# Two-layer network of attention and recurrent mixers with gated feed-forward parts

A Trainium2 kernel in Tile, and a series of changes to it. Each change is traced through the code, then its result is given.

The kernel takes 512 tokens of width 1024 through feed-forward phases and two kinds of mixer phases, which combine several attention and recurrence branches. `split_w` loads weight blocks into `wst` and splits each into an F32R pair, and `lin` and `lin_tok` sum three TensorE products per block into PSUM. ScalarE and VectorE evacuate PSUM and do the norms, softmaxes, gates and scans; GpSimd takes a small share. In the mixers the branches are generators that are woven together, with yields as clock steps and flags such as `done` as conditions, and this fixes the code order. PSUM is eight banks, each a tag with one slot, and every SBUF tag has a fixed number of slots; a slot passes to the next tile of its tag in code order, after all accesses of the earlier tile.

## The inputs

The reference program's inputs, by name, type and shape:

~~~text
x: float32 [1, 512, 1024]
w_in: float32 [2, 1024, 3788]
dn_conv: float32 [2, 4, 1536]
dn_a_log: float32 [2, 4]
dn_dt_bias: float32 [2, 4]
dn_norm: float32 [2, 128]
hg_lb: float32 [2, 256]
hg_norm: float32 [2, 64]
w_out: float32 [2, 1024, 1024]
g_mix_pre: float32 [2, 1024]
g_mix_post: float32 [2, 1024]
g_ffn_pre: float32 [2, 1024]
g_ffn_post: float32 [2, 1024]
ffn_w_up: float32 [2, 1024, 5632]
ffn_conv: float32 [2, 3, 5632]
ffn_w_down: float32 [2, 2816, 1024]
c_2: float32 [1, 1024]
w_ada_2: float32 [2, 1024, 9216]
b_ada_2: float32 [2, 9216]
g_norm_2: float32 [2, 3, 1024]
w_ffn_up_2: float32 [2, 2, 1024, 5632]
w_ffn_down_2: float32 [2, 2, 2816, 1024]
w_in_2: float32 [2, 1024, 2564]
b_fgate_2: float32 [2, 4]
conv_w_2: float32 [2, 4, 512]
conv_b_2: float32 [2, 512]
w_rgate_2: float32 [2, 8, 64, 64]
b_rgate_2: float32 [2, 512]
w_igate_2: float32 [2, 8, 64, 64]
b_igate_2: float32 [2, 512]
lru_lambda_2: float32 [2, 512]
g_qk_2: float32 [2, 2, 64]
g_mix_out_2: float32 [2, 1024]
w_out_2: float32 [2, 1024, 1024]
~~~

## The kernel

This version passes the check below. Parts that the changes do not touch are left out, as marked.

~~~python
from contextlib import ExitStack, contextmanager
import numpy as np
import concourse.bass as bass
import concourse.tile as tile
from concourse import mybir
F32 = mybir.dt.float32
F32R = mybir.dt.float32r
I32 = mybir.dt.int32
AF = mybir.ActivationFunctionType
ALU = mybir.AluOpType
AX = mybir.AxisListType
PSUM = bass.MemoryType.PSUM
MUL, ADD, SUB, MAX, MIN = ALU.mult, ALU.add, ALU.subtract, ALU.max, ALU.min
D, S, FF = 1024, 512, 2816
KD = D // 128
NF = FF // 128
NEG = -1.0e30
EPS = 1.0e-6
WBLK = 8
ALL = slice(0, 512)
HALVES = (slice(0, 256), slice(256, 512))
C1 = {}
# ... lines 23 to 37 left out
TOKC = 332
# ... lines 39 to 57 left out
WPRI = 100000
TOPC, HGC = 2.4, 0.34
FXC, SBC = 2.97, 0.28
CLK2 = {"F": 7.0, "S": 32.0, "U": 93.0}
ROWC = 0.58
FIL = 8.59
UNC, FBC = 2.09, 1.0
TK0, TK1 = ("mm", "mm", "tp", "tp"), ("tp", "tp", "cx", "mm")
ADU, ADD1, ADD2 = 1, 2, 3
STC = 6.27
HPRI, HLAG, MLAG, SQL = 0, 2.25, 1.63, 6.79
RLAG = 2.0
ATC = 2.14
M1B = dict(mm=2, dn=3, sc=1, cx=2)
SCB = ("sc", "sc")
DOB = "sc"
TOPO = (1, 2, 3)
ATB = ("dn", "dn", "cx")
HFF = ([(f"g{d}", 1) for d in range(8)], [(f"g{d}", 1, 1) for d in range(8, 12)])
CLK = {"A": 10.94, "B": 55.01, "C": 60.87, "G": 117.0, "D": 49.46}
def build(tc, a, out, layers=(0, 1), blocks=(1, 2), parts=None, dbg=None):
    nc = tc.nc
    reader = {}
    class Reads:
        def __init__(self, eng):
            self.eng = eng
        def __getattr__(self, name):
            f = getattr(self.eng, name)
            def call(*args, **kw):
                i = f(*args, **kw)
                for x in (*args, *kw.values()):
                    if getattr(x, "space", None) == PSUM:
                        reader[x.tensor.tag] = i.ins.name
                return i
            return call
    V, A, PE, G = Reads(nc.vector), Reads(nc.scalar), nc.tensor, nc.gpsimd
    es = ExitStack()
    ent = es.enter_context
    pers = ent(tc.tile_pool(name="pers", bufs=1))
    wp = ent(tc.tile_pool(name="wp", bufs=2))
    hp = ent(tc.tile_pool(name="hp", bufs=1))
    xp = ent(tc.tile_pool(name="xp", bufs=1))
    sm = ent(tc.tile_pool(name="sm", bufs=2))
    rowp = ent(tc.tile_pool(name="rowp", bufs=1))
    psum = ent(tc.tile_pool(name="psum", bufs=1, space=PSUM, reuse_waits="tile"))
    drp = ent(tc.tile_pool(name="drp", bufs=1, space=bass.MemoryType.DRAM))
    def tt(o, x, y, op):
        return V.tensor_tensor(o, x, y, op=op)
    def ts(o, x, s1, op0, s2=None, op1=None):
        if op1 is None:
            return V.tensor_scalar(o, x, s1, None, op0=op0)
        return V.tensor_scalar(o, x, s1, s2, op0=op0, op1=op1)
    def stt(o, x, s, y, op0, op1):
        return V.scalar_tensor_tensor(o, x, s, y, op0=op0, op1=op1)
    def act(o, x, f, **kw):
        return A.activation(o, x, f, **kw)
    def mm(o, l, r, start=True, stop=True, **kw):
        return PE.matmul(o, l, r, start=start, stop=stop, **kw)
    def bc(x, n):
        return x.unsqueeze(len(x.shape)).to_broadcast([*x.shape, n])
    def dump(name, ap):
        if dbg is not None and name in dbg:
            nc.sync.dma_start(dbg[name], ap)
    state = {"x": "dram"}
    @contextmanager
    def phase(name, **banks):
        with tc.tile_pool(name=name, bufs=2, reuse_waits="tile") as R:
# ... lines 125 to 128 left out
    def bank(b, name):
        return psum.tile([128, 512], F32, tag=f"b{b}", name=name)
    def pst(tag="cx", name="ps"):
        turn = state["banks"][tag]
        turn.append(turn.pop(0))
        return bank(turn[-1], name)
    def pbig():
        state["turn"].append(state["turn"].pop(0))
        return bank(state["turn"][-1], "psl")
# ... lines 138 to 145 left out
    ident = pers.tile([128, 128], F32, name="ident")
    ones = pers.tile([128, 1], F32, name="ones")
    V.memset(ones, 1.0)
    eps = pers.tile([128, 1], F32, name="eps")
    V.memset(eps, EPS)
    col = {}
    for b, n in ((1, N1C), (2, N2C)):
        for l in layers:
            t = pers.tile([128, n], F32, name=f"col{b}{l}")
# ... lines 155 to 160 left out
    def c1(l, n, i=0, w=1):
        return col[1, l][:, C1[n] + i:C1[n] + i + w]
    def c2(l, n, i=0, w=1):
        return col[2, l][:, C2[n] + i:C2[n] + i + w]
    def split_w(src, shape_n, tiles=None, ahead=WPRI):
        with tc.high_priority(offset=WPRI):
            st = wp.tile([128, WBLK * 128], F32, name="wst", bufs=3)
            nc.sync.dma_start(st[:, :shape_n].rearrange("p (k c) -> p k c", k=src.shape[1]), src)
        with tc.high_priority(offset=ahead):
            hi, lo = tiles or [wp.tile([128, WBLK * 128], F32R, name=n, bufs=2) for n in ("whi", "wlo")]
            act(hi[:, :shape_n], st[:, :shape_n], AF.Copy)
            V.tensor_tensor(lo[:, :shape_n], st[:, :shape_n], hi[:, :shape_n].bitcast(F32), op=SUB)
        return hi, lo
    def lin(ps, blocks_, xs, order=None):
        n = sum(kt for _, kt, _ in blocks_)
        i = 0
        for k0, kt, src in blocks_:
            hi, lo = src if isinstance(src, tuple) else split_w(src, kt * 128)
            for q in order or range(kt):
                xh, xl = xs[k0 + q]
                w1, w2 = hi[:, q * 128:(q + 1) * 128], lo[:, q * 128:(q + 1) * 128]
                mm(ps, w1, xh, start=i == 0, stop=False)
                mm(ps, w1, xl, start=False, stop=False)
                mm(ps, w2, xh, start=False, stop=i == n - 1)
                i += 1
        return ps
    def lin_tok(pss, src, c0, c1_, width, xs):
        n = c1_ - c0
        kb = (WBLK * 128) // n
        for k0 in range(0, KD, kb):
            kt = min(kb, KD - k0)
            hi, lo = split_w(src[:, k0:k0 + kt, c0:c1_], kt * n)
            for j in range(4):
                t = slice(j * 128, (j + 1) * 128)
                for q in range(kt):
                    k = k0 + q
                    xh, xl = xs[k]
                    w1, w2 = hi[:, q * n:(q + 1) * n], lo[:, q * n:(q + 1) * n]
                    o = pss[j][:, :n]
                    mm(o, xh[:, t], w1, start=k == 0, stop=False)
                    mm(o, xl[:, t], w1, start=False, stop=False)
                    mm(o, xh[:, t], w2, start=False, stop=k == KD - 1)
    H = [hp.tile([128, 2, 512], F32R, name=f"h{d}") for d in range(KD)]
    X = xp.tile([128, KD, 512], F32, name="x")
    def new_h(d):
        return H[d][:, 0], H[d][:, 1]
    def split(hl, x, cols=slice(None)):
        act(hl[0][:, cols], x, AF.Copy)
        tt(hl[1][:, cols], x, hl[0][:, cols].bitcast(F32), SUB)
    class Sum:
        def __init__(self, pool, tags):
            self.pool, self.tags, self.acc, self.seen = pool, tags, None, set()
        def slot(self, c=ALL):
            (tag, bufs), (tag2, bufs2) = self.tags
            if self.acc is None:
                self.acc = self.pool.tile([128, 512], F32, tag=tag, name="sum", bufs=bufs)
# ... lines 217 to 221 left out
            self.q = self.pool.tile([128, 512], F32, tag=tag2, name="sq", bufs=bufs2)
            return self.q[:, c]
        def put(self, c=ALL, eng=V):
            if not self.first:
                eng.tensor_tensor(self.acc[:, c], self.acc[:, c], self.q[:, c], op=ADD)
# ... lines 227 to 232 left out
    def rstd(v):
        n = v.shape[1]
        r = sm.tile([128, 4], F32, name="nr")
        act(r[:, :n], v, AF.Sqrt, scale=1.0 / D, bias=eps)
        r2 = sm.tile([128, 4], F32, name="nr2")
# ... lines 238 to 246 left out
    def new_row(name):
        return rowp.tile([128, 512], F32, name=name)
    def rsqrt(v, n):
        t = sm.tile([128, 32], I32, name="rqi")
        y = sm.tile([128, 32], F32, name="rqy")
        w = sm.tile([128, 32], F32, name="rqw")
# ... lines 253 to 260 left out
    def blocks_up(w, nt):
        return [(0, KD, w[nt])]
    def blocks_down(w, nt):
        return [(k0, kt, w[nt][:, k0:k0 + kt]) for k0, kt in ((0, 8), (8, 7), (15, 7))]
    def make_h(nxt, d, x, row, pool, tags, c=ALL):
# ... lines 266 to 273 left out
        t = pool.tile([128, 512], F32, tag=tags[-1][0], name="ht", bufs=tags[-1][1])[:, c]
# ... lines 275 to 282 left out
    def warm(x=ones):
        dummy = sm.tile([128, 1], F32, name="dummy")
        act(dummy, x[:, :1], AF.Sqrt)
    def leave1(pool, l, full, tail, mgs, xs, tags, hts, nxt):
# ... lines 287 to 303 left out
        new = state["xx"] = sm.tile([128, 4], F32, name="xx")
# ... lines 305 to 330 left out
    class Mixed:
        def __init__(self, pool, l, mgs, part, tags):
            self.pool, self.l, self.mgs, self.part, self.tags = pool, l, mgs, part, tags
            self.yy = Sum(pool, tags[0])
# ... lines 335 to 342 left out
        def finish(self, xs, nxt, hws):
            pool, mgs = self.pool, self.mgs
            warm()
            row, rbrow = new_row("row"), new_row("rb")
            new = state["xx"] = sm.tile([128, 4], F32, name="xx")
            def update(i):
                c = HALVES[i]
                row_of(rstd(self.yy.cols(pst(name="psn"), 0, c)), rbrow, c)
                yield 2.0
                for d in range(KD):
                    (V if d % 2 else G).tensor_tensor(mgs[i][d], mgs[i][d], rbrow[:, c], op=MUL)
                    tt(xs[d][:, c], xs[d][:, c], mgs[i][d], ADD)
                    if nxt is None:
                        nc.sync.dma_start(out[:, d, c], xs[d][:, c])
                    else:
                        make_h(nxt, d, xs[d], row, pool, (), c)
                    yield 1.0
            def squares(i):
                c = HALVES[i]
                xx = Sum(pool, self.tags[1 + i])
                for d in range(KD):
                    act(xx.slot(c), xs[d][:, c], AF.Square)
                    xx.put(c)
                V.tensor_copy(new[:, 2 * i:2 * i + 2], xx.cols(pst(name="psn"), 0, c))
                yield 1.0
                row_of(rstd(new[:, 2 * i:2 * i + 2]), row, c)
            turn_from(0)
            weave((0.0, self.products(1)), (0.1, update(0)))
            head = Head(nxt, hws)
            head.weights(2, HPRI)
            weave((0.0, head.some(0)), (0.1, update(1)), (8.0, head.some(1)), (MLAG, head.some(0, 2)))
            weave((0.0, head.some(1, 2)), (0.1, squares(0)), (SQL, squares(1)))
            state["head"] = head.pss
            return xs, [new_h(d) for d in range(KD)], row
    def turn_from(n):
        state["turn"] = [(n + i) % 8 for i in range(8)]
    def overlap(ds, part, take, rows, update, nxt, hws, early=False, lag=ROWC, half=0):
        head = Head(nxt, hws) if early else None
        def tail(i):
            for d in ds:
                ps = yield from part(d, HALVES[i])
                take(d, ps, HALVES[i])
# ... lines 385 to 393 left out
    def heads(pool, tags):
        tiles = [None] * (4 - sum(n for _, _, n in tags) // 2)
        each = [t[:, i] for tag, bufs, n in tags
                for t in [pool.tile([128, n, WBLK * 128], F32R, tag=tag, name="hw", bufs=bufs)] for i in range(n)]
        return tiles + [each[i:i + 2] for i in range(0, len(each), 2)]
    class Head:
        def __init__(self, nxt, tiles):
            self.srcs = self.pss = None
            if nxt is None:
                return
            k, l = nxt[:2]
            if k in ("f1", "f2"):
                w = a["w_up1"][l] if k == "f1" else a["w_up2"][l, nxt[2] // 2]
                srcs = [w[n] for n in (0, NF, 1, NF + 1)]
            else:
                w, n0 = (a["w1t"][l], QI0) if k == "m1" else (a["w2t"][l], FX0)
                srcs = [w[n0 + n] for n in range(4)]
            self.srcs, self.tiles, self.parts = srcs, tiles, {}
            self.weights(0)
            self.pss = [bank(b, "psl") for b in range(4)]
        def weights(self, t, ahead=WPRI):
            for n in (t, t + 1) if self.srcs else ():
                self.parts[n] = split_w(self.srcs[n], KD * 128, self.tiles[n], ahead)
# ... lines 417 to 427 left out
    class Leave2:
        def __init__(self, pool, l, j, xs, tags, hts, nxt):
            self.pool, self.l, self.j, self.xs, self.hts, self.nxt = pool, l, j, xs, hts, nxt
            self.xx, self.row = Sum(pool, tags), new_row("row")
# ... lines 432 to 445 left out
        def update(self, i):
            for d in range(KD if self.nxt else 0):
                make_h(self.nxt, d, self.xs[d], self.row, self.pool, self.hts[0], HALVES[i])
                yield 1.0
        def end(self, ds, part, early=False, half=0):
            overlap(ds, part, self.take, self.rows, self.update, self.nxt, heads(self.pool, self.hts[1]), early, half=half)
            return self.xs, [new_h(d) for d in range(KD)], self.row
    def twice(w):
        held = {}
        def blocks(d, c):
            if c == HALVES[0] or d < KD - 2:
                held[d] = split_w(w[d], KD * 128)
            return [(0, KD, held[d])]
# ... lines 459 to 476 left out
    def ffn1(l, xs, hs, rb, nxt):
        with phase(f"f1_{l}", mm=6, cx=2) as R:
# ... lines 479 to 481 left out
            for j in range(NF):
# ... lines 483 to 485 left out
                for nt, ps in up_pair(wu, j, hs):
                    u = R.tile([128, 512], F32, name="fu")
                    tt(u, ps, rb, MUL)
                    c = R.tile([128, 512], F32, name="fc")
# ... lines 490 to 495 left out
                g = R.tile([128, 2, 512], F32R, name=f"g{j}", bufs=1)
                split((g[:, 0], g[:, 1]), y[0])
                gs.append((g[:, 0], g[:, 1]))
            mgs = [R.tile([128, 512], F32, tag=t, name="mg", bufs=2) for t in ("fu", "fu", "fc", "fc")]
            mgs += [R.tile([128, 512], F32, name=f"mg{d}", bufs=1) for d in range(4, KD)]
            def down(d):
                ps = lin(pbig(), blocks_down(wd, d), gs)
                ada_some(ADD1, row, 1)
                return ps
# ... lines 505 to 507 left out
    def held3(pool=None):
# ... lines 509 to 511 left out
        return pairs[:3], (None, None, pairs[3])
    def up_pair(w, j, hs):
        for i, nt in enumerate((j, NF + j)):
            yield nt, lin(pbig(), blocks_up(w, nt), hs) if j > 1 else state["head"][2 * j + i]
    def mix1(l, xs, hs, rb, nxt):
        with phase(f"m1_{l}", **M1B) as R:
            return mix1_in(l, xs, hs, nxt, R)
    def mix1_in(l, xs, hs, nxt, R):
        KC = R.tile([128, _K1.shape[1]], F32, name="k1c", bufs=1)
# ... lines 521 to 528 left out
        def rep8(m, n=8):
            return m.unsqueeze(1).to_broadcast([128, n, 64])
        if state["x"] == "sbuf":
            xd = drp.tile([128, KD, 512], F32, name=f"xd{l}")
# ... lines 533 to 537 left out
        def proj(nt):
            return lin(pst("mm", "psl"), blocks_up(wt, nt), hs)
        N1 = R.tile([128, 4, TOKC], F32, name="n1", bufs=1)
        def tokens():
            pss = [pst(t, "pst") for t in ("mm", "mm", "cx", "dn")]
            lin_tok(pss, a["w1n"][l], 0, TOKC, TOKC, hs)
            for j in range(4):
                act(N1[:, j], pss[j][:, :TOKC], AF.Copy)
        om = [None] * 8
        def out_tile(k):
            if om[k] is None:
                om[k] = new_h(k)
            return om[k]
        sa = {}
        def dsa_index():
            qi = [R.tile([128, 512], F32, name=f"qi{t}", bufs=1) for t in range(2)]
            for q, ps in zip(qi, state["head"]):
                act(q, ps, AF.Copy)
            kk = R.tile([128, 512], F32, name="kk", bufs=1)
            act(kk, state["head"][2], AF.Copy)
            ks = R.tile([128, 512], F32, name="ks", bufs=1)
# ... lines 559 to 561 left out
        def dsa_scores():
            wis = R.tile([128, 4, 4], F32, name="wis", bufs=1)
            ts(wis, N1[:, :, 328:332], 0.0625, MUL)
            for blk in TOPO:
                n = 128 * (blk + 1)
                w = R.tile([128, n], F32, name=f"sc{blk}", bufs=1)
                for t in range(2):
                    pss = pair(sa["qi"][t], blk, sa["ki"], n, "cx")
                    for h, ps in zip((2 * t, 2 * t + 1), pss):
                        r = R.tile([128, 512], F32, name="dt", bufs=2)
# ... lines 572 to 581 left out
        def dsa_top():
            for blk in TOPO:
                w = sa["w", blk]
                for _ in range(16):
                    m8 = sm.tile([128, 8], F32, name="m8")
# ... lines 587 to 591 left out
        def dsa_q():
            sa["q"] = []
            for t in range(2):
                q = R.tile([128, 512], F32, tag=f"qi{t}", name=f"bq{t}", bufs=1)
# ... lines 596 to 598 left out
        def dsa_attend(t, blk):
            n = 128 * (blk + 1)
            q0 = slice(blk * 128, blk * 128 + 128)
            po = pst(ATB[2], name="pso")
            pss = pair(sa["q"][t], blk, sa["k"], n, ATB[0])
            pp = [softmax(R, ps, n, sa["b", blk][:, :n], X[:, hh] if t else ("dt", 2)) for hh, ps in enumerate(pss)]
            pts = [transpose_blocks(R, p, blk + 1, ATB[1]) for p in pp]
            for kb in range(blk + 1):
                for hh, pt in ((1, pts[1]), (0, pts[0])):
                    mm(po[64 * hh:64 * hh + 64, :128], N1[:, kb, 256:320], pt[:, kb * 128:kb * 128 + 128],
                       start=kb == 0, stop=kb == blk)
            act(sa["q"][t][:, q0], po[:, :128], AF.Copy)
            yield FBC * (4.0 + 1.6 * blk)
        dn = {}
        def dn_gates():
            def s16(name):
                return R.tile([128, 4, 4], F32, name=name, bufs=1)
            z = s16("dz")
            tt(z, N1[:, :, 324:328], c1(l, "dtb", 0, 4).unsqueeze(1).to_broadcast([128, 4, 4]), ADD)
            e = s16("de")
            act(e, z, AF.Abs)
            act(e, e, AF.Exp, scale=-1.0)
            act(e, e, AF.Ln, bias=1.0)
            stt(z, z, 0.0, e, MAX, ADD)
            ea = s16("dea")
            act(ea[:, 0], c1(l, "alog", 0, 4), AF.Exp)
            g = s16("dg")
            tt(g, z, ea[:, 0].unsqueeze(1).to_broadcast([128, 4, 4]), MUL)
            ts(g, g, -1.0, MUL)
            be = s16("dbe")
            act(be, N1[:, :, 320:324], AF.Tanh, scale=0.5)
            ts(be, be, 0.5, MUL, 0.5, ADD)
            bh = s16("dbh")
            ts(bh, be, 0.5, MUL)
            ps = pst()
            gf = g.rearrange("p j h -> p (j h)")
            ls = (kc["upto"], kc["after"], ones.to_broadcast([128, 128]))
            for i, m in enumerate(ls):
                mm(ps[:, 16 * i:16 * i + 16], m, gf)
            G = s16("dG")
            V.tensor_copy(G.rearrange("p j h -> p (j h)"), ps[:, :16])
            E = R.tile([128, 3, 4, 4], F32, name="dE", bufs=1)
            act(E.rearrange("p a j h -> p (a j h)"), ps[:, :48], AF.Exp)
            dn.update(be=be, bh=bh, G=G, E=E)
        def dn_conv(h, i, dst):
# ... lines 644 to 646 left out
            y = R.tile([128, 512], F32, name="dy", bufs=2)
# ... lines 648 to 651 left out
            u = R.tile([128, 512], F32, name="du", bufs=2)
            act(u, y, AF.Tanh, scale=0.5)
            stt(dst, u, 1.0, y, ADD, MUL)
        KQ, CC, MQ, UF, TB = {}, {}, {}, {}, {}
        def blk(j):
            return slice(j * 128, j * 128 + 128)
        def dn_head(h):
            p, hh = divmod(h, 2)
            kq = KQ[h] = R.tile([128, 2, 512], F32, name=f"KQ{h}", bufs=1)
            VT = R.tile([128, 512], F32, tag="dsq", name="VT", bufs=2)
# ... lines 662 to 665 left out
            v8 = sm.tile([128, 8], F32, name="v8")
            for i in range(2):
                pn = pst("dn")
                for j in range(4):
                    PE.transpose(pn[:, blk(j)], kq[:, 1 - i, blk(j)], ident)
                    sq = R.tile([128, 128], F32, name="osq", bufs=2)
# ... lines 672 to 674 left out
            cc = CC[h] = R.tile([128, 5, 4], F32, name=f"CC{h}", bufs=1)
# ... lines 676 to 687 left out
            dS = R.tile([128, 4, 128], F32, name="dS", bufs=1)
# ... lines 689 to 698 left out
            t1 = R.tile([128, 4, 128], F32, name="t1", bufs=2)
# ... lines 700 to 704 left out
            if hh == 0:
                MQ[p] = R.tile([128, 2, 4, 128], F32, name=f"MQ{p}", bufs=1)
                UF[p] = R.tile([128, 8, 128], F32, name=f"UF{p}", bufs=1)
                TB[p] = R.tile([128, 2, 8, 64], F32, name="TNb", bufs=1)
# ... lines 709 to 726 left out
        def dn_inverse(p):
            MT, U = TB[p][:, 0], TB[p][:, 1]
            def flat(x):
                return x.rearrange("p m c -> p (m c)")
            TN = R.tile([128, 2, 8, 64], F32, name="TNa", bufs=1)
            T, N = TN[:, 0], TN[:, 1]
# ... lines 733 to 737 left out
            for lv in range(1, 6):
# ... lines 739 to 743 left out
                P = R.tile([128, 8, 64], F32, name="P", bufs=1)
# ... lines 745 to 761 left out
            P = R.tile([128, 8, 64], F32, name="P", bufs=1)
# ... lines 763 to 769 left out
        def dn_scan(p):
            st = None
            hs = (2 * p, 2 * p + 1)
            for j in range(4):
                if j == 0:
                    O = R.tile([128, 2, 128], F32, name=f"dO{p}", bufs=1)
                else:
                    O = X[:, 4 + 2 * p:6 + 2 * p, (j - 1) * 128:j * 128]
                u = R.tile([128, 2, 128], F32, tag=f"dU{p}", name="dU", bufs=1)
# ... lines 779 to 781 left out
                if j:
# ... lines 783 to 785 left out
                    rt = R.tile([128, 2, 128], F32, tag="dr", name="dr", bufs=1)
# ... lines 787 to 799 left out
                if j < 3:
                    s2 = R.tile([128, 2, 128], F32, name=f"dS{p}", bufs=2)
# ... lines 802 to 815 left out
                for hh in range(2):
                    sq = R.tile([128, 128], F32, name="osq", bufs=2)
                    c = 8 * (j // 2) + 4 * (j % 2) + 2 * p + hh
                    act(sq, O[:, hh], AF.Square, accum_out=dn["v"][:, c:c + 1])
        def head_rms(src, O, n, w, eps_=EPS):
            sq = R.tile([128, 512], F32, name="dsq", bufs=2)
            sqv = sq[:, :n * w].rearrange("p (h d) -> p h d", d=w)
            act(sqv, src, AF.Square)
            v = sm.tile([128, 8], F32, name="v8")
# ... lines 825 to 827 left out
        def dn_out(p, j, O, r):
# ... lines 829 to 834 left out
            of32 = R.tile([128, 2, 128], F32, name="dof", bufs=1)
# ... lines 836 to 840 left out
        def gate_tile(nt, dst):
            ps = proj(nt)
            y = R.tile([128, 512], F32, name="du", bufs=2)
# ... lines 844 to 846 left out
        def hg_in():
            lb = R.tile([128, 4], F32, name="hlb", bufs=1)
            if l == 0:
                V.memset(lb[:, 0:2], 0.0)
            else:
                e = R.tile([128, 2, 2], F32, name="hle", bufs=1)
# ... lines 853 to 860 left out
            sc = R.tile([128, 512], F32, tag="R2", name="hsc", bufs=1)
            V.memset(sc, 1.0)
            V.memset(sc[:, 0:512:64], 0.0)
            f = R.tile([128, 2, 512], F32, name="hf", bufs=1)
            qs = R.tile([128, 2, 512], F32, tag="hqk", name="hq", bufs=2)
            ks = R.tile([128, 2, 512], F32, tag="hqk", name="hk", bufs=2)
            for t in range(2):
                q = qs[:, t]
                ps = proj(CQ0 + t)
                th = R.tile([128, 512], F32, tag="du", name="th", bufs=2)
# ... lines 871 to 887 left out
        def hg_intra(t):
            q, k, B = hg["q", t], hg["k", t], hg["B", t]
            At = R.tile([128, 8, 64], F32, tag="t1", name="hA", bufs=2)
            V.memset(At, 0.0)
            hg["A", t] = At
            for lv in range(6, -1, -1):
                if lv < 6:
                    h = 1 << lv
                    d = R.tile([128, 512], F32, tag="dy", name="hd", bufs=2)
# ... lines 897 to 917 left out
        def hg_state(t):
# ... lines 919 to 921 left out
            d = R.tile([128, 512], F32, tag="dy", name="hd", bufs=2)
# ... lines 923 to 925 left out
            gl = R.tile([128, 8], F32, name="hgl", bufs=2)
            act(gl, last, AF.Exp)
            e = R.tile([128, 512], F32, tag="dy", name="hqd", bufs=2)
# ... lines 929 to 933 left out
            kdn = R.tile([128, 4, 128], F32, tag="R2", name="hkd", bufs=1)
# ... lines 935 to 942 left out
            Ss = R.tile([128, 8, 64], F32, name="hS", bufs=1)
# ... lines 944 to 949 left out
        def hg_out(t, gs):
# ... lines 951 to 958 left out
            O = R.tile([128, 512], F32, tag="dy", name="hO", bufs=2)
# ... lines 960 to 976 left out
        gn = R.tile([128, 2], F32, name="gn", bufs=1)
# ... lines 978 to 980 left out
        dn["v"] = R.tile([128, 16], F32, name="ov", bufs=1)
# ... lines 982 to 988 left out
        def outputs():
            while not dn["z"]:
                yield 1.0
            for j in range(4):
                if j % 2 == 0:
                    while not {("O", 0, j + 1), ("O", 1, j + 1)} <= set(dn):
                        yield 1.0
                    v = sm.tile([128, 8], F32, name="ov")
# ... lines 997 to 1003 left out
        def gates():
            yield from dsa_q()
            for t in range(2):
                gs = R.tile([128, 512], F32, name="hgs", bufs=2)
# ... lines 1008 to 1010 left out
            for p in range(2):
                while ("U", 1) not in dn:
                    yield 1.0
                zs[p] = R.tile([128, 2, 512], F32, tag="TN" + "ab"[p], name="zs", bufs=1)
# ... lines 1015 to 1032 left out
        mo = [R.tile([128, 4, 256], F32, tag=f"KQ{i}", name=f"mo{i}", bufs=1) for i in range(4)]
        mgs = [[mo[2 * i + d // 4][:, d % 4] for d in range(KD)] for i in range(2)]
        wo = twice(a["w_out1"][l])
        def part(d, c):
            return lin((pst("mm", "psl") if state["mixer"] else pbig())[:, c], wo(d, c),
                       [(hi[:, c], lo[:, c]) for hi, lo in om])
        mixed = Mixed(R, l, mgs, part, [(("P", 1), ("dsq", 2)), (("R2", 1), ("dsq", 2)), (("t1", 2), ("dt", 2))])
        def first_half():
            while not {"delta", "sparse0", "sparse1", "hgrn"} <= done:
                yield 0.5
            yield from mixed.products(0)
        def scores():
            yield from dsa_scores()
            yield from dsa_top()
        def sparse(t):
            while len(sa.get("q", ())) < 2 or ("U", 1) not in dn:
                yield 0.5
            yield ATC * t
            while t and ("O", 0, 3) not in dn:
                yield 0.5
            for blk in range(4):
                while ("b", blk) not in sa:
                    yield 0.5
                yield from dsa_attend(t, blk)
                if blk % 2:
                    while not dn["z"]:
                        yield 1.0
                    c = HALVES[blk // 2]
# ... lines 1061 to 1072 left out
        state["x"] = "sbuf"
        hws = heads(R, [(t, b, 1) for t, b in (("MQ0", 1), ("MQ1", 1), ("hqk", 2), ("hqk", 2), ("hf", 1), ("TNa", 1),
                                               ("TNb", 1), ("n1", 1))])
        return mixed.finish([X[:, d] for d in range(KD)], nxt, hws)
    def pair(q, blk, ks, n, tag):
        pss = [pst(tag) for _ in range(2)]
        other = reader.get(pss[1].tensor.tag)
        for hh, ps in enumerate(pss):
            hf = slice(64 * hh, 64 * hh + 64)
            m = mm(ps[:, :n], q[hf, blk * 128:blk * 128 + 128], ks[hh][hf, :n])
            if hh == 0 and other is not None:
                tc.add_manual_dep(m.ins, other, mybir.DependencyInfo(mybir.DependencyClass.Sync,
                                                                     mybir.DependencyReason.DATA), reason="side by side")
        return pss
    def softmax(R, ps, n, bias, to=("dt", 2)):
        lg = R.tile([128, 512], F32, tag=to[0], name="lg", bufs=to[1]) if isinstance(to, tuple) else to
        lg = lg[:, :n]
        mx = sm.tile([128, 4], F32, name="mx")
        V.tensor_tensor_reduce(lg, ps[:, :n], bias, 1.0, -3.0e38, ADD, MAX, mx[:, 0:1])
        ts(mx[:, 1:2], mx[:, 0:1], -1.0, MUL)
        state["exp"] = act(lg, lg, AF.Exp, bias=mx[:, 1:2], accum_out=mx[:, 2:3])
        V.reciprocal(mx[:, 3:4], mx[:, 2:3])
        ts(lg, lg, mx[:, 3:4], MUL)
        return lg
    def transpose_blocks(R, p, nb, tag="cx", to=("pT", 2)):
        pt = pst(tag)
        for kb in range(nb):
            PE.transpose(pt[:, kb * 128:kb * 128 + 128], p[:, kb * 128:kb * 128 + 128], ident)
        t = R.tile([128, 512], F32, tag=to[0], name="pT", bufs=to[1])
        act(t[:, :nb * 128], pt[:, :nb * 128], AF.Copy)
        return t
    mods = {}
    def ada_row(pool):
        t = pool.tile([128, D], F32, name="crow", bufs=1)
        if "c" not in state:
            nc.sync.dma_start(t, a["c"].to_broadcast([128, D]))
            act(t, t, AF.Silu)
            state["c"] = drp.tile([128, D], F32, name="cd")
# ... lines 1111 to 1114 left out
    def ada_step(l, n, row):
        if (l, "raw") not in mods:
            mods[l, "raw"] = pers.tile([128, 72], F32, name=f"mod{l}")
        st = wp.tile([128, WBLK * 128], F32, name="wst", bufs=3)
# ... lines 1119 to 1130 left out
    def ada_todo():
        for l in layers:
            for n in range(72):
                yield l, n
# ... lines 1135 to 1147 left out
    def mod(l, j, t, d):
        assert (l, j) in ended
        n = 24 * j + 8 * t + d
        return mods[l, "raw"][:, n:n + 1]
    def ffn2(l, j, xs, hs, rb, nxt):
        i = j // 2
        with phase(f"f2_{l}{j}", mm=6, cx=2) as R:
# ... lines 1155 to 1157 left out
            for n in range(NF):
# ... lines 1159 to 1161 left out
                y = R.tile([128, 512], F32, name="fy")
                act(y, pg, AF.Silu)
                tt(y, y, pu, MUL)
                g = R.tile([128, 2, 512], F32R, name=f"g{n}", bufs=1)
# ... lines 1166 to 1175 left out
            return end.end((KD - 2, KD - 1), halves(lambda d: blocks_down(wd, d), gs, held3(R)))
    def mix2(l, j, xs, hs, rb, nxt):
        with phase(f"m2_{l}", mm=2, po=2, cx=2, tp=2) as R:
            return mix2_in(l, xs, hs, nxt, R)
    def mix2_in(l, xs, hs, nxt, R):
        KC = R.tile([128, _K2.shape[1]], F32, name="k2c", bufs=1)
# ... lines 1182 to 1188 left out
        WG = {}
        for n in ("wr", "wi"):
            t = R.tile([128, 4, 128], F32, name=f"g{n}", bufs=1)
# ... lines 1192 to 1196 left out
        wt = a["w2t"][l]
        state["mixer"] = True
        def proj(nt):
            return lin(pst("mm", "psl"), blocks_up(wt, nt), hs)
        N2 = R.tile([128, 4, TOKC2], F32, name="n2", bufs=1)
        def tokens(i):
            c0, c1_ = (0, 256, TOKC2)[i:i + 2]
            pss = [pst(t, "pst") for t in (TK1 if i else TK0)]
            lin_tok(pss, a["w2n"][l], c0, c1_, TOKC2, hs)
            for j in range(4):
                act(N2[:, j, c0:c1_], pss[j][:, :c1_ - c0], AF.Copy)
        ys = [None] * 8
        done = set()
        def attend(pp, nb, po, v0, q0, to=("pT", 2)):
            pts = [transpose_blocks(R, p, nb, "tp", to) for p in pp]
            for kb in range(nb):
                for hh, pt in ((1, pts[1]), (0, pts[0])):
                    mm(po[64 * hh:64 * hh + 64, q0], N2[:, kb, v0 + 64 * hh:v0 + 64 * hh + 64],
                       pt[:, kb * 128:kb * 128 + 128], start=kb == 0, stop=kb == nb - 1, skip_group_check=True)
        fx = {}
        def fox_in():
            pq = pst()
            raw = R.tile([128, 4, 512], F32, name="fraw", bufs=1)
            gq = R.tile([128, 1], F32, name="gq", bufs=1)
            ts(gq, c2(l, "gqk", 0), 0.125, MUL)
            for i in range(4):
                ps = state["head"][i]
                tag, bufs = (("nsq", 2), ("nsq", 2), ("nacc", 1), ("pT", 2))[i]
                sq = R.tile([128, 512], F32, tag=tag, name="nsq", bufs=bufs)
                act(sq, ps, AF.Square)
                for j in range(4):
                    mm(pq[:, 8 * i + 2 * j:8 * i + 2 * j + 2], sq[:, j * 128:j * 128 + 128], kc["half"])
                act(raw[:, i], ps, AF.Copy, scale=gq if i < 2 else c2(l, "gqk", 1))
            tokens(1)
            yield 6.0
            v = sm.tile([128, 32], F32, name="v32")
            ts(v, pq[:, :32], 1.0 / 64, MUL, EPS, ADD)
            r = rsqrt(v, 32)
            for i in range(4):
                e = R.tile([128, 8, 64], F32, name="fe", bufs=2)
                V.tensor_copy(e, bc(r[:, 8 * i:8 * i + 8], 64))
                pr = pst()
                for j in range(4):
                    PE.transpose(pr[:, j * 128:j * 128 + 128],
                                 e[:, 2 * j:2 * j + 2].rearrange("p h d -> p (h d)"), ident)
                tt(raw[:, i], raw[:, i], pr, MUL)
                yield 1.0
            fx["q"], fx["k"] = (raw[:, 0], raw[:, 1]), (raw[:, 2], raw[:, 3])
        def fox_gates():
            z = R.tile([128, 4, 4], F32, name="fz", bufs=1)
            b = c2(l, "bfg", 0, 4).unsqueeze(1).to_broadcast([128, 4, 4])
            tt(z, N2[:, :, 512:516], b, ADD)
            e = R.tile([128, 20], F32, name="fe1", bufs=1)
# ... lines 1250 to 1258 left out
            one = R.tile([4, 512], F32, name="f1", bufs=1)
            V.memset(one, 1.0)
            FT = R.tile([4, 512], F32, name="fT", bufs=1)
# ... lines 1262 to 1265 left out
            FN = R.tile([128, 16], F32, name="fN", bufs=1)
            V.tensor_copy(FN, pn[:, :16])
            fx["FT"], fx["FN"] = FT, FN
        def fox_row(h):
            pf = pst(name="pf")
            mm(pf, kc["sel"][:4, h * 128:h * 128 + 128], fx["FT"])
            row = R.tile([128, 512], F32, name=f"frow{h}", bufs=1)
            V.tensor_copy(row, pf)
            return row
        def fox_attend(t):
# ... lines 1276 to 1278 left out
            for blk in range(4):
                n = 128 * (blk + 1)
                q0 = slice(blk * 128, blk * 128 + 128)
                fbs = []
                for h, row in zip(heads_, rows_):
                    fb = R.tile([128, 512], F32, tag=("fb", "sbe")[t], name="fb", bufs=2)
                    act(fb[:, :n], row[:, :n], AF.Identity, scale=-1.0,
                        bias=fx["FN"][:, 4 * blk + h:4 * blk + h + 1])
                    tt(fb[:, n - 128:n], fb[:, n - 128:n], kc["causal"], ADD)
                    fbs.append(fb)
                pss = pair(fx["q"][t], blk, [fx["k"][t]] * 2, n, "cx")
                pp = [softmax(R, ps, n, fb[:, :n], (("dt", "sbE")[t], 2)) for ps, fb in zip(pss, fbs)]
                attend(pp, blk + 1, po, 256 + t * 128, q0, (("pT", "sbs")[t], 2))
                yield 4.0 + 1.6 * blk
            act(fx["q"][t], po, AF.Copy)
            ys[6 + t] = fx["q"][t]
            done.add(6 + t)
        sb = {}
        def sb_in():
            for i in range(4):
                t = R.tile([128, 512], F32, name=f"sb{i}", bufs=1)
                act(t, proj(8 + i), AF.Copy, scale=0.125 if i < 2 else 1.0)
                sb[i] = t
                yield 5.2
        def sb_attend(t, i):
            if i == 0:
                sb["po", t] = pst("po", "pso")
            po = sb["po", t]
            for blk in (2 * i, 2 * i + 1):
                n = 128 * (blk + 1)
                q0 = slice(blk * 128, blk * 128 + 128)
                EE = []
                for hh, ps in enumerate(pair(sb[t], blk, [sb[2 + t]] * 2, n, "cx")):
                    be = R.tile([128, 512], F32, tag=("sbe", "fb")[t], name="sbe", bufs=2)
                    s = R.tile([128, 512], F32, tag=("sbs", "dt")[t], name="sbs", bufs=2)
                    with tc.issue_after(lru["gelu" if i else "sqrt"].ins):
                        act(be[:, :n], ps[:, :n], AF.Sigmoid)
                        sb["last"] = act(s[:, :n], ps[:, :n], AF.Sigmoid, scale=-1.0)
                    tag, bufs = (("sbE", 2), (f"frow{1 + hh}", 1))[t]
                    E = R.tile([128, 512], F32, tag=tag, name="sbE", bufs=bufs)
                    V.memset(E[:, n - 1:n], 1.0)
                    V.tensor_tensor_scan(E[:, 0:n - 1][:, ::-1], s[:, 1:n][:, ::-1],
                                         kc["ones0"][:, 513 - n:512][:, ::-1], 1.0, op0=MUL, op1=MAX)
                    tt(E[:, :n], E[:, :n], be[:, :n], MUL)
                    tt(E[:, n - 128:n], E[:, n - 128:n], kc["past"], MUL)
                    EE.append(E)
                attend(EE, blk + 1, po, t * 128, q0)
                yield 4.0 + 1.8 * blk
            c = HALVES[i]
            act(sb[t][:, c], po[:, c], AF.Copy)
            ys[4 + t] = sb[t]
            done.add((4 + t, i))
        lru = {}
        sp = R.tile([128, 4, 4], F32, name="sp", bufs=1)
        hb = R.tile([128, 8], F32, name="hb", bufs=1)
        ts(hb, col[2, l][:, C2["br"]:C2["br"] + 8], 0.5, MUL)
        def lru_small(e):
            ts(sp[:, 1], c2(l, "lam", 0, 4), -1.0, MUL, 0.0, MAX)
            tt(sp[:, 0], e, sp[:, 1], ADD)
            ts(sp[:, 1], sp[:, 0], -4.0, MUL)
        def lru_in(t):
            ps = proj(t)
            u = R.tile([128, 512], F32, tag="ht", name="lu", bufs=2)
# ... lines 1342 to 1346 left out
            if t == 0:
                for n in ("r", "i", "a"):
                    lru[n] = R.tile([128, 4, 512], F32, name="l" + n, bufs=1)
# ... lines 1350 to 1363 left out
        def lru_gate():
            g = R.tile([128, 4, 512], F32, name="lg", bufs=1)
            lru["g"] = g
            for t in range(3):
                act(g[:, t], proj(4 + t), AF.Copy)
                yield 5.2
            last = proj(7)
            yield 5.2
            yield from wait((4, 0), (5, 0))
            with tc.issue_after(sb["last"].ins):
                lru["gelu"] = act(g[:, :3], g[:, :3], AF.Gelu_apprx_tanh)
            with tc.issue_after(lru["gelu"].ins):
                lru["gelu"] = act(g[:, 3], last, AF.Gelu_apprx_tanh)
        def lru_scan(t):
            r, i_, A_ = (lru[n][:, t] for n in ("r", "i", "a"))
            stt(r, A_, 1.0, r, ADD, MUL)
            stt(i_, r, 0.5, i_, MUL, MUL)
            V.tensor_tensor_scan(r, A_, i_, 0.0, op0=MUL, op1=ADD)
        def lru_out():
            g = lru["g"]
            for t in range(4):
                r = lru["r"][:, t]
                tt(r, r, g[:, t], MUL)
                ys[t] = r
        om = [new_h(k) for k in range(KD)]
        def stats(grp, tag, c=ALL):
            sq = [R.tile([128, 512], F32, tag=t, name="nsq", bufs=b)[:, c] for t, b in (("nacc", 1), ("nsq", 2))]
            acc = None
            for n, k in enumerate(grp):
                if n > 1:
                    sq[1] = R.tile([128, 512], F32, tag="nsq", name="nsq", bufs=2)[:, c]
                act(sq[n > 0], ys[k][:, c], AF.Square)
                if 0 < n < len(grp) - 1:
                    tt(sq[0], sq[0], sq[1], ADD)
            ps = pst(name="psn")
            w = (c.stop - c.start) // 128
            for n, q in enumerate(sq):
                for j in range(w):
                    mm(ps[:, j:j + 1], q[:, j * 128:j * 128 + 128], ones, start=n + j == 0, stop=n > 0 and j == w - 1)
            r = sm.tile([128, 4], F32, name="nr")[:, :w]
            ts(r, ps[:, :w], 1.0 / (128 * len(grp)), MUL, EPS, ADD)
            rows[tag] = row_of(rsqrt(r, w), rows.get(tag) or R.tile([128, 512], F32, name=tag, bufs=1), c)
        rows = {}
        def close(grp, tag, c=ALL):
            for k in grp:
                y = ys[k][:, c]
                stt(y, y, c2(l, "gmix", k), rows[tag][:, c], MUL, MUL)
                split(om[k], y, c)
        def wait(*names):
            while not set(names) <= done:
                yield 0.5
        def fox(t):
            if t == 0:
# ... lines 1417 to 1419 left out
                done.add("fox")
            yield from wait("fox")
            yield FXC * t
            yield from fox_attend(t)
        def fill():
            for t in range(4):
                lru_in(t)
                yield 6.5
            yield from wait("fox")
            for t in range(4):
                r = lru["r"][:, t]
                ts(r, r, 1.0, ADD, sp[:, 1, t:t + 1], MUL)
            done.add("lru")
            yield from sb_in()
            tokens(0)
            done.add("sb")
            yield 10.0
            yield from lru_gate()
            done.add("gate")
        def unit():
            yield from wait("lru", 6, 7)
            lru_decay()
            done.add("decay")
            stats((6, 7), "r6")
            yield 2.0
            for t in range(4):
                lru_scan(t)
                yield 2.0
            yield from wait("gate")
            lru_out()
            done.add("gelu")
            close((6, 7), "r6")
            yield UNC
            stats((4, 5), "r4", HALVES[0])
            close((4, 5), "r4", HALVES[0])
            yield UNC
            stats((0, 1, 2, 3), "r0")
            close((0, 1, 2, 3), "r0")
            yield UNC
            done.add("half")
        def stick(t):
            yield from wait("sb", "decay")
            yield SBC * t
            yield from sb_attend(t, 0)
            yield from wait("gelu")
            yield SBC * t
            yield from sb_attend(t, 1)
# ... lines 1467 to 1475 left out
        def first_half():
            yield from wait("half")
            state["mixer"] = False
            for d in range(KD):
# ... lines 1480 to 1482 left out
        def second_half():
            yield from wait((4, 1), (5, 1))
            stats((4, 5), "r4", HALVES[1])
            close((4, 5), "r4", HALVES[1])
# ... lines 1487 to 1492 left out
    def start(nxt):
        with phase("start", mm=2, cx=6) as R:
# ... lines 1495 to 1503 left out
            new = state["xx"] = sm.tile([128, 4], F32, name="xx")
# ... lines 1505 to 1533 left out
    def tiles(w):
        k, n = w.shape
        return w.reshape(k // 128, 128, n // 128, 128).transpose(2, 1, 0, 3)
    def toks(w):
        k, n = w.shape
        return w.reshape(k // 128, 128, n).transpose(1, 0, 2)
    def vec(v):
        return v.reshape(-1, 128).T
    def rep(v):
        return np.broadcast_to(v[None], (128, v.shape[0]))
    def dup(v):
        return np.concatenate([v, v])[:, None]
# ... lines 1546 to 1593 left out
PARTS = [("m1", 0), ("f1", 0), ("m1", 1), ("f1", 1)]
for _l in range(2):
    PARTS += [("f2", _l, 0), ("m2", _l, 1), ("f2", _l, 2)]
def kernel(**inputs):
# ... lines 1598 to 1601 left out
    aps = {k: nc.dram_tensor("in_" + k, v.shape, mybir.dt.from_np(v.dtype), kind="ExternalInput").ap()
           for k, v in arrays.items()}
    out = nc.dram_tensor("out_0", (128, KD, S), F32, kind="ExternalOutput").ap()
# ... lines 1605 to 1610 left out
~~~

## The check

Each version is built for the chip and then run in the instruction-level simulator with its race detector on. The run must end, and the outputs must be finite and agree with the reference within bounds. A version can fail by a data race (a PSUM bank conflict among them), a semaphore race, a deadlock, NaN or inf, wrong values, a read of memory that it has not written, or a refusal by the build. The simulator fills memory that was never written with NaN and refuses most reads of bytes that still belong to an earlier tile. Tile gives a tile its slot at its first write; tiles of one tag take their slots in the order in which the code first writes them, while other ready work may be reordered; a deadlock over slots is found when the kernel is built.

## Change 1, to the kernel above

~~~diff
--- before.py
+++ after.py
@@ -169,7 +169,8 @@
         with tc.high_priority(offset=ahead):
             hi, lo = tiles or [wp.tile([128, WBLK * 128], F32R, name=n, bufs=2) for n in ("whi", "wlo")]
             act(hi[:, :shape_n], st[:, :shape_n], AF.Copy)
-            V.tensor_tensor(lo[:, :shape_n], st[:, :shape_n], hi[:, :shape_n].bitcast(F32), op=SUB)
+            eng = G if state.get("mixer") else V
+            eng.tensor_tensor(lo[:, :shape_n], st[:, :shape_n], hi[:, :shape_n].bitcast(F32), op=SUB)
         return hi, lo
     def lin(ps, blocks_, xs, order=None):
         n = sum(kt for _, kt, _ in blocks_)
~~~

While `state["mixer"]` is set, `split_w` has GpSimd instead of VectorE subtract `hi` from `st` to form `lo`. Two things are to be checked: whether the GpSimd subtraction touches only SBUF and leaves in the F32R `lo` the remainder that `lin` and `lin_tok` need, and whether the slots of `wst`, `whi` and `wlo` are always released with GpSimd now among their users.

`split_w` loads `st` from pool `wp`, writes `hi` with `act(hi[:, :shape_n], st[:, :shape_n], AF.Copy)` and then subtracts on `eng`. Neither `wp` nor the phase pools that supply `tiles` are opened with `space=PSUM`, so all three operands lie in SBUF. The Trainium skill's "GPSIMD Engine Reference" gives that engine no PSUM access and says that its ordinary elementwise path computes in fp32. The inputs, the F32R output and the `shape_n` columns are unchanged. With `TOKC` = 332, `lin_tok` splits 996, 996 and 664 columns and reads exactly those. `lo` holds the needed remainder.

`wst` has 3 slots, `whi` and `wlo` 2 each. A `wst` tile of `split_w` is read by the copy and the subtraction, a `whi` tile by the subtraction and the matmuls, a `wlo` tile by the `w2` matmuls. The subtraction needs `st`, `hi` and a `wlo` slot; that slot is freed by matmuls of earlier calls, never of its own. The accesses that a release waits for are the same ones with one of them on another engine, so no circle arises and every slot returns.

Verdict: it passes the check.

Result: the version passed the check.

## Change 2, on top of change 1

~~~diff
--- before.py
+++ after.py
@@ -77,20 +77,7 @@
 CLK = {"A": 10.94, "B": 55.01, "C": 60.87, "G": 117.0, "D": 49.46}
 def build(tc, a, out, layers=(0, 1), blocks=(1, 2), parts=None, dbg=None):
     nc = tc.nc
-    reader = {}
-    class Reads:
-        def __init__(self, eng):
-            self.eng = eng
-        def __getattr__(self, name):
-            f = getattr(self.eng, name)
-            def call(*args, **kw):
-                i = f(*args, **kw)
-                for x in (*args, *kw.values()):
-                    if getattr(x, "space", None) == PSUM:
-                        reader[x.tensor.tag] = i.ins.name
-                return i
-            return call
-    V, A, PE, G = Reads(nc.vector), Reads(nc.scalar), nc.tensor, nc.gpsimd
+    V, A, PE, G = nc.vector, nc.scalar, nc.tensor, nc.gpsimd
     es = ExitStack()
     ent = es.enter_context
     pers = ent(tc.tile_pool(name="pers", bufs=1))
@@ -605,7 +592,7 @@
             pp = [softmax(R, ps, n, sa["b", blk][:, :n], X[:, hh] if t else ("dt", 2)) for hh, ps in enumerate(pss)]
             pts = [transpose_blocks(R, p, blk + 1, ATB[1]) for p in pp]
             for kb in range(blk + 1):
-                for hh, pt in ((1, pts[1]), (0, pts[0])):
+                for hh, pt in enumerate(pts):
                     mm(po[64 * hh:64 * hh + 64, :128], N1[:, kb, 256:320], pt[:, kb * 128:kb * 128 + 128],
                        start=kb == 0, stop=kb == blk)
             act(sa["q"][t][:, q0], po[:, :128], AF.Copy)
@@ -1077,13 +1064,9 @@
         return mixed.finish([X[:, d] for d in range(KD)], nxt, hws)
     def pair(q, blk, ks, n, tag):
         pss = [pst(tag) for _ in range(2)]
-        other = reader.get(pss[1].tensor.tag)
         for hh, ps in enumerate(pss):
             hf = slice(64 * hh, 64 * hh + 64)
-            m = mm(ps[:, :n], q[hf, blk * 128:blk * 128 + 128], ks[hh][hf, :n])
-            if hh == 0 and other is not None:
-                tc.add_manual_dep(m.ins, other, mybir.DependencyInfo(mybir.DependencyClass.Sync,
-                                                                     mybir.DependencyReason.DATA), reason="side by side")
+            mm(ps[:, :n], q[hf, blk * 128:blk * 128 + 128], ks[hh][hf, :n])
         return pss
     def softmax(R, ps, n, bias, to=("dt", 2)):
         lg = R.tile([128, 512], F32, tag=to[0], name="lg", bufs=to[1]) if isinstance(to, tuple) else to
@@ -1211,7 +1194,7 @@
         def attend(pp, nb, po, v0, q0, to=("pT", 2)):
             pts = [transpose_blocks(R, p, nb, "tp", to) for p in pp]
             for kb in range(nb):
-                for hh, pt in ((1, pts[1]), (0, pts[0])):
+                for hh, pt in enumerate(pts):
                     mm(po[64 * hh:64 * hh + 64, q0], N2[:, kb, v0 + 64 * hh:v0 + 64 * hh + 64],
                        pt[:, kb * 128:kb * 128 + 128], start=kb == 0, stop=kb == nb - 1, skip_group_check=True)
         fx = {}
~~~

The change drops the `Reads` wrapper and the manual dependency in `pair`, and issues the two heads' matmuls into `po` in ascending order. Two things are to be checked: whether each matmul of `pair` still waits for the last reader of its own bank without that dependency, and whether a `start=kb == 0` matmul on one half of `po` leaves the other half's accumulation intact.

`pair` calls `pst(tag)` twice, and each call rotates the tag's list of banks. `cx` has 2 banks in both mixers and `dn` has 3, so the two tiles lie in different banks. `bank` makes each one a tile of tag `f"b{b}"` in a pool with `bufs=1`. Its first write, the matmul in `pair`, gets the slot only when every access of that bank's earlier tile is over, the last reader included. The removed edge tied the `hh == 0` matmul to the reader of `pss[1]`'s bank, which is not its own. Each matmul keeps its wait.

In `po`, `hh` 0 writes partitions 0 to 63 and `hh` 1 writes 64 to 127. The Trainium skill's page "PSUM — Partial Sum Buffer" says that a starting matmul clears written-bits, not data, over its bank in the 32-partition quadrants it writes: 0 and 1 here, 2 and 3 there. Each half therefore sees its own start at `kb == 0` and then only additions, in either order. A later block's start in `attend` leaves finished columns' data in place. Both halves stay intact.

Verdict: it passes the check.

Result: the version passed the check.

## Change 3, on top of change 1

~~~diff
--- before.py
+++ after.py
@@ -185,9 +185,10 @@
                 mm(ps, w2, xh, start=False, stop=i == n - 1)
                 i += 1
         return ps
-    def lin_tok(pss, src, c0, c1_, width, xs):
+    def lin_tok(pss, src, c0, c1_, width, xs, between=()):
         n = c1_ - c0
         kb = (WBLK * 128) // n
+        between = list(between)
         for k0 in range(0, KD, kb):
             kt = min(kb, KD - k0)
             hi, lo = split_w(src[:, k0:k0 + kt, c0:c1_], kt * n)
@@ -201,6 +202,8 @@
                     mm(o, xh[:, t], w1, start=k == 0, stop=False)
                     mm(o, xl[:, t], w1, start=False, stop=False)
                     mm(o, xh[:, t], w2, start=False, stop=k == KD - 1)
+                if between:
+                    between.pop(0)()
     H = [hp.tile([128, 2, 512], F32R, name=f"h{d}") for d in range(KD)]
     X = xp.tile([128, KD, 512], F32, name="x")
     def new_h(d):
@@ -1200,10 +1203,10 @@
         def proj(nt):
             return lin(pst("mm", "psl"), blocks_up(wt, nt), hs)
         N2 = R.tile([128, 4, TOKC2], F32, name="n2", bufs=1)
-        def tokens(i):
+        def tokens(i, between=()):
             c0, c1_ = (0, 256, TOKC2)[i:i + 2]
             pss = [pst(t, "pst") for t in (TK1 if i else TK0)]
-            lin_tok(pss, a["w2n"][l], c0, c1_, TOKC2, hs)
+            lin_tok(pss, a["w2n"][l], c0, c1_, TOKC2, hs, between)
             for j in range(4):
                 act(N2[:, j, c0:c1_], pss[j][:, :c1_ - c0], AF.Copy)
         ys = [None] * 8
@@ -1217,6 +1220,7 @@
         fx = {}
         def fox_in():
             pq = pst()
+            sqs = []
             raw = R.tile([128, 4, 512], F32, name="fraw", bufs=1)
             gq = R.tile([128, 1], F32, name="gq", bufs=1)
             ts(gq, c2(l, "gqk", 0), 0.125, MUL)
@@ -1225,10 +1229,12 @@
                 tag, bufs = (("nsq", 2), ("nsq", 2), ("nacc", 1), ("pT", 2))[i]
                 sq = R.tile([128, 512], F32, tag=tag, name="nsq", bufs=bufs)
                 act(sq, ps, AF.Square)
-                for j in range(4):
-                    mm(pq[:, 8 * i + 2 * j:8 * i + 2 * j + 2], sq[:, j * 128:j * 128 + 128], kc["half"])
+                sqs.append(sq)
                 act(raw[:, i], ps, AF.Copy, scale=gq if i < 2 else c2(l, "gqk", 1))
-            tokens(1)
+            def sums(i, j):
+                o = 8 * i + 2 * j
+                return lambda: mm(pq[:, o:o + 2], sqs[i][:, j * 128:j * 128 + 128], kc["half"])
+            tokens(1, [sums(i, j) for i in range(4) for j in range(4)])
             yield 6.0
             v = sm.tile([128, 32], F32, name="v32")
             ts(v, pq[:, :32], 1.0 / 64, MUL, EPS, ADD)
@@ -1380,11 +1386,11 @@
             stt(r, A_, 1.0, r, ADD, MUL)
             stt(i_, r, 0.5, i_, MUL, MUL)
             V.tensor_tensor_scan(r, A_, i_, 0.0, op0=MUL, op1=ADD)
-        def lru_out():
+        def lru_out(c):
             g = lru["g"]
             for t in range(4):
                 r = lru["r"][:, t]
-                tt(r, r, g[:, t], MUL)
+                tt(r[:, c], r[:, c], g[:, t, c], MUL)
                 ys[t] = r
         om = [new_h(k) for k in range(KD)]
         def stats(grp, tag, c=ALL):
@@ -1447,17 +1453,20 @@
                 lru_scan(t)
                 yield 2.0
             yield from wait("gate")
-            lru_out()
+            close((6, 7), "r6")
+            lru_out(HALVES[0])
             done.add("gelu")
-            close((6, 7), "r6")
             yield UNC
             stats((4, 5), "r4", HALVES[0])
+            stats((0, 1, 2, 3), "r0", HALVES[0])
             close((4, 5), "r4", HALVES[0])
-            yield UNC
-            stats((0, 1, 2, 3), "r0")
-            close((0, 1, 2, 3), "r0")
+            close((0, 1, 2, 3), "r0", HALVES[0])
             yield UNC
             done.add("half")
+            lru_out(HALVES[1])
+            stats((0, 1, 2, 3), "r0", HALVES[1])
+            close((0, 1, 2, 3), "r0", HALVES[1])
+            yield UNC
         def stick(t):
             yield from wait("sb", "decay")
             yield SBC * t
~~~

The change issues the `pq` matmuls between the steps of `lin_tok` and handles the gated LRU outputs and their norm in column halves. Two things are to be checked: whether all sixteen closures made by `sums` are called before `pq[:, :32]` is read, and whether `om[0]` to `om[3]` are written in `HALVES[1]` before `second_half` leads to their use.

`between.pop(0)()` stands after the `q` loop, inside `for j in range(4)`, so it runs once per pair of `k0` and `j`. `tokens(1)` starts at column 256 and the last columns of `N2` that a printed line reads are `N2[:, :, 512:516]`, so `n` is 260. Then `kb` is 1024 // 260 = 3, `k0` takes 0, 3 and 6, and there are 3 × 4 = 12 calls. The list holds 16 closures in order of `i`. The 12 that run fill columns 0 to 23; `sums(3, 0)` to `sums(3, 3)`, for columns 24 to 31, never run, and nothing empties the list afterwards.

`ts(v, pq[:, :32], ...)` reads all 32 columns. The last 8 still belong to the bank's earlier tile, so the read is refused. On a chip, stale values would scale `raw[:, 3]`.

For `om`, no yield separates `done.add("half")` from `close((0, 1, 2, 3), "r0", HALVES[1])`. After `"gelu"`, `unit` needs two `UNC` steps, 4.18, while `sb_attend(t, 1)` yields 7.6 and 9.4 before the flags that `second_half` awaits. That place is in order.

Verdict: it reads memory that it has not written, or goes out of bounds.

Result: the version read memory that it had not written, or went out of bounds.

~~~text
RuntimeError: Attempt to read data for psum tensor ps_17444 (id: 617) accessed memory that's potentially conflicting with
  - psl_16825 (line 130, 
~~~

## Change 4, on top of change 2

~~~diff
--- before.py
+++ after.py
@@ -589,7 +589,8 @@
             q0 = slice(blk * 128, blk * 128 + 128)
             po = pst(ATB[2], name="pso")
             pss = pair(sa["q"][t], blk, sa["k"], n, ATB[0])
-            pp = [softmax(R, ps, n, sa["b", blk][:, :n], X[:, hh] if t else ("dt", 2)) for hh, ps in enumerate(pss)]
+            pp = [softmax(R, ps, n, sa["b", blk][:, :n], tag)
+                  for ps, tag in zip(pss, ((("dt", 2),) * 2, (("dS", 1), ("P", 1)))[t])]
             pts = [transpose_blocks(R, p, blk + 1, ATB[1]) for p in pp]
             for kb in range(blk + 1):
                 for hh, pt in enumerate(pts):
~~~

In `dsa_attend` the softmax results for `t == 1` move from `X[:, hh]` to single-buffered tiles under the tags `dS` and `P`. Two things are to be checked: whether `dn_head` and `dn_inverse` have made their last use of `dS` and `P` before `sparse(1)` first writes there, and whether `P` is free again when the `yy` sum of `Mixed` takes it.

`dn_head` makes `dS` and `dn_inverse` makes `P`, each with `bufs=1`; `dn_scan` uses the separate tags `f"dS{p}"`. `sparse(1)` starts after `("U", 1)` and `("O", 0, 3)`. No printed line of those functions reads a softmax result, so their tiles end without help from `sparse(1)` and the slots pass on.

`Mixed` receives `(("P", 1), ("dsq", 2))`, so the accumulator of `yy` takes the one slot of `P`. `finish` opens with `update(0)`, which reads `yy`, beside `products(1)`; so `products(0)` in `first_half` has filled it. `sparse` closes a half at each odd `blk` with `c = HALVES[blk // 2]`, and `part` draws `pst("mm", "psl")` while the mixer still runs. `yy` thus likely takes `P` with `sparse(1)` still owing part of `HALVES[1]`.

The next `hh` 1 tile `lg` needs `P`: 1 slot, held by `yy`. That ends with `self.yy.cols` in `update(1)`, which needs `products(1)`, which reads `om` over `HALVES[1]`, which needs this `lg`. The circle is closed and the build deadlocks.

Verdict: it deadlocks.

Result: the version deadlocked.

~~~text
DeadlockException: Deadlock detected!
Tile lg_3819 (needed by I-3821, InstCustomDveAnt from kernel.py::1076) is waiting for a slot of tag 'P' of pool 'm1_0' (bufs=1); all of that tag's slots are held by sum_3611.
Tile whi_4096 (needed by I-4098, InstActivation from kernel.py::100) is waiting for a slot of tag 'whi' (without tag= or offset=, a tile's tag is its name) of pool 'wp' (bufs=2); all of that tag's slots are held by whi_3922, whi_3957.
Tile wst_4215 (needed by I-4216, InstDMACopy from kernel.py::155) is waiting for a slot of tag 'wst' (without tag= or offset=, a tile's tag is its name) of pool 'wp' (bufs=3); all of that tag's slots are held by wst_4094, wst_4137, wst_4180.
[cut]
~~~

## Change 5, on top of change 2

~~~diff
--- before.py
+++ after.py
@@ -589,7 +589,8 @@
             q0 = slice(blk * 128, blk * 128 + 128)
             po = pst(ATB[2], name="pso")
             pss = pair(sa["q"][t], blk, sa["k"], n, ATB[0])
-            pp = [softmax(R, ps, n, sa["b", blk][:, :n], X[:, hh] if t else ("dt", 2)) for hh, ps in enumerate(pss)]
+            pp = [softmax(R, ps, n, sa["b", blk][:, :n], tag)
+                  for ps, tag in zip(pss, ((("dt", 2),) * 2, (("dS", 1), ("P", 1)))[t])]
             pts = [transpose_blocks(R, p, blk + 1, ATB[1]) for p in pp]
             for kb in range(blk + 1):
                 for hh, pt in enumerate(pts):
@@ -1036,8 +1037,6 @@
             while len(sa.get("q", ())) < 2 or ("U", 1) not in dn:
                 yield 0.5
             yield ATC * t
-            while t and ("O", 0, 3) not in dn:
-                yield 0.5
             for blk in range(4):
                 while ("b", blk) not in sa:
                     yield 0.5
~~~

The softmax results for `t == 1` move from `X` to the tags `dS` and `P`, and `sparse(1)` no longer waits for `("O", 0, 3)`. Two things are to be checked: whether the wait for `("U", 1)` alone places the last uses of `dS` and `P` before the new writes, and whether `sparse(1)` can run beside `dn_scan` without a cyclic wait over shared slots or PSUM banks.

`dn_head` and `dn_inverse` hold `dS` and `P` with `bufs=1`, and `sparse` still waits for `("U", 1)`. A single slot passes on in code order, and neither function reads a softmax result in its printed lines, so their tiles end by themselves. In its printed lines `dn_scan` allocates `dO`, `dU` and `dS` with the digit of `p`, `dr` and `osq`; `dsa_attend` allocates none of these, and neither reads the other's result in the printed lines. The two places show no circle.

What decides is the third user of `P`. `Mixed` passes `(("P", 1), ("dsq", 2))` to `Sum`, so `yy` accumulates there. It is filled from `products(0)`, since `update(0)` reads it at the start of `finish`. `first_half` covers only `HALVES[0]`, and `sparse` closes that half at `blk` 1, while `blk` 3 still has to wait for `("b", 3)`, which `dsa_top` sets last, so `sparse(1)` likely still owes part of `HALVES[1]` when `yy` takes the slot.

Its next `hh` 1 `lg` then asks for `P`, 1 of 1 held. `yy` lives until `update(1)` in `finish`; that follows `products(1)`, which needs `om` over `HALVES[1]` and so this very `lg`. Nothing can move: a deadlock.

Verdict: it deadlocks.

Result: the version deadlocked.

~~~text
DeadlockException: Deadlock detected!
Tile lg_3819 (needed by I-3821, InstCustomDveAnt from kernel.py::1074) is waiting for a slot of tag 'P' of pool 'm1_0' (bufs=1); all of that tag's slots are held by sum_3611.
Tile whi_4096 (needed by I-4098, InstActivation from kernel.py::100) is waiting for a slot of tag 'whi' (without tag= or offset=, a tile's tag is its name) of pool 'wp' (bufs=2); all of that tag's slots are held by whi_3922, whi_3957.
Tile wst_4215 (needed by I-4216, InstDMACopy from kernel.py::155) is waiting for a slot of tag 'wst' (without tag= or offset=, a tile's tag is its name) of pool 'wp' (bufs=3); all of that tag's slots are held by wst_4094, wst_4137, wst_4180.
[cut]
~~~
